# A change to a kernel

A Trainium2 kernel in raw Bass. Each change is traced through the code before it is run; then its result is given, and at the end why.

## The inputs

From the reference program:

~~~python
D_MODEL = 1024
BATCH = 1
SEQ = 512
DEPTH = 2
CHUNK = 64
N_MIXERS = 2
N_SSD_LAYERS = (DEPTH + 1) // 2
N_SWA_LAYERS = DEPTH // 2
EPS = 1e-6
D_FF = 4 * D_MODEL
SSD_HEAD_DIM = 64
SSD_INNER = (3 * D_MODEL) // 2
SSD_HEADS = SSD_INNER // SSD_HEAD_DIM
SSD_GROUPS = 4
SSD_STATE = 128
SSD_CONV = 4
SSD_GN = SSD_GROUPS * SSD_STATE
SSD_CONV_DIM = SSD_INNER + 2 * SSD_GN
SSD_IN = SSD_INNER + SSD_CONV_DIM + SSD_HEADS
SWA_HEAD_DIM = 64
SWA_Q_HEADS = D_MODEL // SWA_HEAD_DIM
SWA_KV_HEADS = 4
SWA_WINDOW = 128
SWA_WINDOW_CHUNKS = SWA_WINDOW // CHUNK
SWA_Q_WIDTH = SWA_Q_HEADS * SWA_HEAD_DIM
SWA_KV_WIDTH = SWA_KV_HEADS * SWA_HEAD_DIM
SWA_IN = SWA_Q_WIDTH + 2 * SWA_KV_WIDTH
MEM_TOKENS = 256
MEM_HEADS = 4
MEM_HEAD_DIM = 128
MEM_WIDTH = MEM_HEADS * MEM_HEAD_DIM
REL_BUCKETS = 32
REL_MAX_DIST = 128
kernel_name = "hybrid_ssd_swa_sink_memxattn_trunk"
~~~

The reference program's inputs, by name, type and shape:

~~~text
x: float32 [1, 512, 1024]
mem: float32 [1, 256, 1024]
ssd_w_in: float32 [1, 1024, 4632]
ssd_conv_w: float32 [1, 4, 2560]
ssd_conv_b: float32 [1, 2560]
ssd_dt_bias: float32 [1, 24]
ssd_A_log: float32 [1, 24]
ssd_D: float32 [1, 24]
ssd_gate_norm: float32 [1, 1536]
ssd_w_out: float32 [1, 2048, 1024]
swa_w_in: float32 [1, 1024, 2048]
swa_sinks: float32 [1, 16]
swa_w_out: float32 [1, 1536, 1024]
rel_bias: float32 [32, 16]
mem_norm: float32 [2, 1024]
w_mem_kv: float32 [2, 1024, 1024]
norm_mix_pre: float32 [2, 1024]
norm_mix_post: float32 [2, 1024]
norm_mlp_pre: float32 [2, 1024]
norm_mlp_post: float32 [2, 1024]
w_up: float32 [2, 1024, 4096]
w_down: float32 [2, 4096, 1024]
~~~

## The kernel

This version passes the check below. Parts that the changes do not touch are left out, as marked.

~~~python
import math
from contextlib import ExitStack
import numpy as np
import concourse.bass as bass
from concourse import mybir
F32 = mybir.dt.float32
F32R = mybir.dt.float32r
ALU = mybir.AluOpType
ACT = mybir.ActivationFunctionType
AX = mybir.AxisListType
P = 128
T, D, FF, M = 512, 1024, 4096, 256
KT, NT, MT = D // P, T // P, M // P
EPS = 1e-6
HD, SH, SG, SR = 64, 24, 4, 6
SI = SH * HD
XBC = SI + 2 * SG * P
TAPS = 4
C_DT, C_QM0 = SI + XBC, SI + XBC + SH
QH, KVH, CH = 16, 4, 64
NCH = T // CH
MH = 4
NBUCKET, REL = 32, 192
LOOK = 3
WARM = 14
B_GRP = (0, 3, 5, 7)
B_C = 1
B_Z = (2, 4, 6)
G_Z = 3
B_Q0, N_Q0 = 8, 8
B_MEM, N_MEM = 9, 9
B_W0, N_W0 = 13, 13
B_F0, N_F0 = 17, 15
B_KV, N_KV = 33, 27
B_QA, N_QA = 34, 28
B_QB, N_QB = 35, 29
B_Q1, N_Q1 = 36, 30
B_W1, N_W1 = 37, 31
B_F1, N_F1 = 40, 33
N_PANELS = 4 * (B_F1 + 16)
ARENA = 211968
U_AT = 93
POOL = 83456
R_RAW, R_ABS, R_E, R_1E, R_LN, R_E1, R_T, R_Q, R_DT, R_DA, R_CS, R_AFT, R_TOT, R_A = range(14)
R_SUM, R_AFTDT = R_E, R_1E
U_MEM = 8
U0 = [None, 0, 16, 24, 32]
UNITS = NT * SG
UNIT_START = (10, 12, 14, 17, 20, 22, 25, 28, 30, 33, 36, 38, 41, 44, 46, 49)
UNIT_AT = {p: v for v, p in enumerate(UNIT_START)}
# ... lines 51 to 56 stand in the diff
GATE_AT = {36: 0, 39: 1, 43: 2}
def conv_of(g):
    return (0, 2, 3, 4)[g]
def offs(v):
    return 3 * (v // NT) + v % NT
def sts(v):
    return 3 * ((v + NT) // NT - 1) + min((v + NT) % NT + 1, 3)
def decs(v):
    return 2 * (v // NT) + min(v % NT, 2)
def z_blocks_done(g):
    return B_Z[min(g, 2)] + 1
F_W0, F_F0, F_KV, F_QA, F_QB, F_Q1, F_W1, F_F1 = 13, 14, 24, 25, 26, 27, 28, 29
SLOT0 = 4 * B_QB
W_FIRST = 1
W_TURN = {6 + 2 * u: u for u in range(2 * NCH)}
W_LAST = 38
Q_FIRST = 14
Q_OUT = {14: (1, 2), 16: (3,)}
QM_OUT = {30: (0, 1, 2), 32: (3,)}
M_FIRST = (38, 39)
M_TURN = {41 + n: n for n in range(2 * MH)}
M_LAST = 50
def bucket_onehot():
    rel = np.arange(-127, 65)
    n = np.abs(rel)
    f = np.float32
    large = 8 + (np.log(np.maximum(n, 1).astype(f) / f(8)) / f(math.log(16)) * f(8)).astype(np.int32)
    bucket = np.where(rel > 0, 16, 0) + np.where(n < 8, n, np.minimum(large, 15))
    return (np.arange(NBUCKET)[:, None] == bucket[None, :]).astype(f)
def build(nc, a, out):
    ctx = ExitStack()
    with ctx:
        def sem(name):
            return ctx.enter_context(nc.semaphore(name))
        base = (nc.sbuf_base + 31) // 32 * 32
        ctx.enter_context(nc.sbuf_tensor("arena", [P, ARENA // 4], F32))
        pool = base + POOL
        at = [base]
        def put(name, shape, dt=F32, off=None):
            size = int(np.prod(shape[1:])) * 4
            where = at[0] if off is None else pool + int(off * 1024)
            assert where + size <= base + ARENA, name
            if off is None:
                at[0] += (size + 31) // 32 * 32
            return nc.alloc_sbuf_tensor_at(name, shape, dt, offset=where)
        raw = [put(f"raw{i}", [P, 2, 512]) for i in range(2)]
        whi = [put(f"whi{i}", [P, 2, 512], F32R) for i in range(4)]
        wlo = [put(f"wlo{i}", [P, 2, 512], F32R) for i in range(4)]
        ht_at = at[0]
        h = put("h", [P, NT, D])
        kv_at = at[0]
        memKT = [put(f"memKT{i}", [P, MH, M]) for i in range(2)]
        memV = [put(f"memV{i}", [P, MT, MH * P]) for i in range(2)]
        ident = put("ident", [P, P])
        upper = put("upper", [P, P])
        after = put("after", [P, P])
        ones = put("ones", [P, P])
        par = put("par", [P, 192])
        small_at = at[0]
        small = put("small", [P, 14, NT * SH])
        msum = put("msum", [P, 4, 16])
        gsum = put("gsum", [P, 2, 16])
        sink_row = put("sink_row", [P, QH])
        sinkb = put("sinkb", [P, 2, 8])
        eps = put("eps", [P, 8])
        stat = put("stat", [P, 8, 16])
        tok_rms = put("tok_rms", [P, 3, 8])
        bcast = put("bcast", [P, 3, SH])
        assert at[0] <= pool, at[0] - pool
        uhi = put("uhi", [P, KT, T], F32R, U_AT)
        ulo = put("ulo", [P, KT, T], F32R, U_AT + 16)
        x_tok = put("x_tok", [P, NT, D], F32, 24)
        xn = put("xn", [P, NT, D], F32, 40)
        par_rows = put("par_rows", [P, 2, P], F32, 60)
        rb = put("rb", [NBUCKET, QH], F32, 61)
        onehot = put("onehot", [NBUCKET, REL], F32, 61.25)
        rel_t = put("rel_t", [QH, REL], F32, 62.25)
        msq = put("msq", [P, D], F32, 64)
        zeros = put("zeros", [P, P], F32, 76)
        mem_tok = [nc.alloc_sbuf_tensor_at(f"mem_tok{t}", [P, D], F32, offset=kv_at + 4096 + 8192 * t)
# ... lines 137 to 211 left out
        N_OUT = (N_W0, N_F0 + 10, N_W1, N_F1 + 10)
        F_DOWN = (F_W0, F_F0 + 9, F_W1, F_F1 + 9)
        E_OUT = (4 * B_W0 + 8, 4 * B_F0 + 56, 4 * B_W1 + 6, 4 * B_F1 + 56)
        E_NORM = (4 * B_W0 + 16, 4 * B_F0 + 64, 4 * B_W1 + 12, 4 * B_F1 + 64)
# ... lines 216 to 234 left out
        ss0_done, bias0_done, og_done, ss1_done, root_done = (
            sem(n) for n in ("ss0_done", "bias0_done", "og_done", "ss1_done", "root_done"))
        og1_done, h_half, h_done, hs_done, hroot_done = (
            sem(n) for n in ("og1_done", "h_half", "h_done", "hs_done", "hroot_done"))
# ... lines 239 to 268 left out
        def group_ready(eng, n, p_end, b):
            if b < 3:
                eng.wait_ge(out_ready, 3 * n + b + 1)
            else:
                eng.wait_ge(panel_done, p_end)
        block = ctx.enter_context(nc.Block())
        @block.sync
        def _(sp):
# ... lines 277 to 297 left out
            def rows_behind(p):
# ... lines 299 to 301 left out
                elif p in UNIT_AT and p > 12:
                    load_rows(UNIT_AT[p])
# ... lines 304 to 317 left out
            for n in range(4):
                one[B_MEM + n] = view(a["w_mem_kv"][n // 2], 0, 2)[:, n % 2]
# ... lines 320 to 432 left out
        def _(act):
# ... lines 434 to 436 left out
            def hi(blk, q):
# ... lines 438 to 444 left out
                if isinstance(blk, int) and B_MEM <= blk < B_W0:
                    for k in range(2):
                        gain = g_mem[(blk - B_MEM) // 2][:, 2 * q + k:2 * q + k + 1]
# ... lines 448 to 468 left out
            def mem_copy(i, j, part):
                n = 2 * i + j
                if j == 0:
                    for b in (2 * part, 2 * part + 1):
                        group_ready(act, N_MEM + n, 4 * (B_MEM + n) + 4, b)
                        act.activation(memKT[i][:, b, :], G[b][:, 0:M], ACT.Copy).then_inc(bank_free[b], 1)
                else:
                    t = part
                    group_ready(act, N_MEM + n, 4 * (B_MEM + n) + 4, 2 * t + 1)
# ... lines 478 to 514 left out
            def memory_step(i, mp, mpT, yh, B, n, next_panel):
# ... lines 516 to 518 left out
                if next_panel is not None:
                    ahead(*next_panel)
# ... lines 521 to 528 left out
            def z_out(j):
                n = B_Z[j]
                act.wait_ge(xbc_done, 4 * CONV_IN[n] + 4)
                for b in range(4):
                    group_ready(act, n, 4 * n + 4, b)
# ... lines 534 to 536 left out
            def conv_out(o, n):
                for b, ch in enumerate(channels(o)):
                    group_ready(act, n, 4 * n + 4, b)
                    act.activation(xconv[o][:, b, :], G[b][:, :], ACT.Copy)
                    if o >= 1:
                        act.wait_ge(xbc_done, 4 * o + b - 3)
                    act.activation(conv[b][:, :], G[b][:, :], ACT.Identity, scale=conv_w[:, TAPS - 1, ch:ch + 1],
                                   bias=conv_b[:, ch:ch + 1]).then_inc(bank_free[b], 1)
            def conv_tanh(o, b0):
                if b0 == 2:
                    act.wait_ge(xbc_done, 4 * o + 2)
                for b in (b0, b0 + 1):
                    act.wait_ge(conv_ready, 4 * o + b + 1)
                    act.activation(tanh[b % 2][:, :], conv[b][:, :], ACT.Tanh).then_inc(x_tanh, 1)
            def unit_exp(v):
                act.wait_ge(s_seg, v + 1)
                act.activation(csrow[v % 3][:, :, :], csrow[v % 3][:, :, :], ACT.Exp).then_inc(s_exp, 1)
            def unit_turned(v):
                act.wait_ge(s_tr, v + 1)
                if v >= 2:
                    act.wait_ge(s_y, v - 1)
                act.activation(xtok[v % 2][:, :], X[0][:, :], ACT.Copy).then_inc(s_xread, 1)
            def unit_off(v):
                g, c = divmod(v, NT)
                if c == 0:
                    return
                act.wait_ge(s_off, offs(v))
                act.wait_ge(s_gated, v)
                for h in range(SR):
                    x = SH * c + SR * g + h
                    off = act.activation(yoff[:, HD * h:HD * h + HD], X[0][:, HD * h:HD * h + HD], ACT.Copy,
                                         scale=small[:, R_CS, x:x + 1])
                off.then_inc(s_offread, 1)
            def gate_square(v):
                g, c = divmod(v, NT)
                act.wait_ge(s_gated, v + 1)
                if v >= 1:
                    act.wait_ge(s_gsq, v)
                act.activation(ysq[:, :], sz_t[:, c, 384 * g:384 * g + 384], ACT.Square,
                               accum_out=gsum[:, 0, v:v + 1]).then_inc(s_gsq, 1)
            def gate_sqrt(v0, v1):
                act.wait_ge(s_gsq, v1)
                act.activation(gsum[:, 1, v0:v1], gsum[:, 0, v0:v1], ACT.Sqrt, bias=eps[:, 0:1],
                               scale=SG / SI).then_inc(gate_root, 1)
            def first_steps(blk, q):
                if (blk, q) == (0, 0):
                    for i, name in enumerate(("ssd_dt_bias", "ssd_A_log", "ssd_D")):
                        act.dma_start(bcast[:, i, :], a[name].to_broadcast([P, SH])).then_inc(bc_in, 16)
                    act.dma_start(rb[:, :], a["rel_bias"]).then_inc(rel_in, 16)
                    act.dma_start(onehot[:, :], a["onehot"]).then_inc(rel_in, 16)
                elif (blk, q) == (0, 1):
                    act.wait_ge(dtw_in, 16)
                    act.activation(dthi, dtw[:, :, :], ACT.Copy).then_inc(dthi_done, 1)
                elif (blk, q) == (1, 0):
                    act.wait_ge(dt_mm, 1)
                    act.activation(dtT[:, :], X[1][0:2 * SH, :], ACT.Copy).then_inc(dt_copied, 1)
                    act.wait_ge(bc_in, 48)
                    act.activation(small[:, R_A, 0:SH], bcast[:, 1, :], ACT.Exp).then_inc(dt_act, 1)
                    act.wait_ge(dt_dve, 2)
                    act.activation(small[:, R_E, :], small[:, R_ABS, :], ACT.Exp, scale=-1.0).then_inc(dt_act, 1)
                    act.wait_ge(dt_dve, 3)
                    act.activation(small[:, R_LN, :], small[:, R_1E, :], ACT.Ln).then_inc(dt_act, 1)
                elif (blk, q) == (1, 2):
                    act.wait_ge(cs_mm, 3)
                    act.activation(small[:, R_SUM, :], X[1][:, 0:NT * SH], ACT.Copy).then_inc(cs_raw, 1)
                    act.activation(small[:, R_CS:R_TOT + 1, :],
                                   X[1][:, 0:3 * NT * SH].rearrange("p (a n) -> p a n", a=3),
                                   ACT.Exp).then_inc(cs_exp, 1)
                elif (blk, q) == (1, 3):
                    act.wait_ge(cs_tr, 1)
                    act.activation(csT[:, :], X[2][0:NT * SH, 0:P], ACT.Copy).then_inc(cs_turned, 1)
                    act.wait_ge(cs_turned, 1)
                    act.dma_start(cs_rows.rearrange("u (h l) -> (u h) l", l=P), csT[:, :]).then_inc(cs_out, 16)
                elif (blk, q) == (2, 0):
                    act.wait_ge(rel_mm, 1)
                    act.activation(rel_t[:, :], X[3][0:QH, 256:256 + REL], ACT.Copy).then_inc(rel_sb, 1)
                elif (blk, q) == (4, 2):
                    act.wait_ge(rel_sb, 1)
                    act.dma_start(skew.rearrange("h (q r) -> h q r", r=REL),
                                  rel_t[:, :].unsqueeze(1).to_broadcast([QH, CH, REL])).then_inc(rel_out, 16)
                    act.dma_start(sink_row[:, :], a["swa_sinks"].to_broadcast([P, QH])).then_inc(sink_in, 16)
            def panel(p, next_panel=None):
                v = UNIT_AT.get(p - 3)
                if v is not None:
# ... lines 621 to 629 stand in the diff
                    gate_sqrt(8, 12)
                if next_panel is not None and p % 4 == 3:
                    mem_copy(*divmod(p // 4 - B_MEM, 2), 0)
                v = UNIT_AT.get(p - 1)
                if v is not None:
                    unit_off(v)
                v = UNIT_AT.get(p)
                ahead_of_hi = v is not None and v % NT == 0
                if ahead_of_hi:
                    unit_turned(v)
                if next_panel is not None:
                    i, j = divmod(p // 4 - B_MEM, 2)
                    ahead(*next_panel)
                    if p % 4 == 3:
                        mem_copy(i, j, 1)
# ... lines 645 to 651 stand in the diff
            for blk in range(B_W0):
                o = CONV_IN.get(blk)
                for q in range(4):
                    if blk < B_MEM:
                        ahead(blk, (q,))
                    first_steps(blk, q)
                    if o is not None and q in (1, 2):
                        conv_tanh(o, 2 * q - 2)
                    panel(4 * blk + q, None if blk < B_MEM else (blk, (q,)))
                if blk in B_Z:
                    z_out(B_Z.index(blk))
                elif blk < B_Q0:
                    conv_out(CONV_IN[blk + 1], blk)
                elif blk == B_Q0:
                    act.wait_ge(xbc_done, 20)
                    for b in range(4):
                        group_ready(act, N_Q0, 4 * B_Q0 + 4, b)
                        act.activation(qmT0[:, b, :], G[b][:, :], ACT.Copy,
                                       scale=float(P) ** -0.5).then_inc(bank_free[b], 1)
            def mixer_out_panel(q):
                todo = (B_W0 + q // 4, (q % 4,))
                if q == 0:
                    ahead(*todo)
                    todo = None
                    panel(4 * B_W0)
                    gate_sqrt(12, 16)
                    act.wait_ge(rel_out, 16)
                    memory_exp(0, mp0, BM, 0)
                for b in range(4):
                    n = MA_STEP.get((4 * B_W0 + q, b))
                    if n is not None:
                        memory_step(0, mp0, mpT0, ymhi0, BM, n, todo)
                        todo = None
                    f = Y0_SLOT.get((4 * B_W0 + q, b))
                    if f is not None and f >= 9:
                        y0_hi(f)
                if todo is not None:
                    ahead(*todo)
                if q == 6:
                    memory_out(0, ymhi0, BM, MH - 1)
            def bias_rows():
                act.wait_ge(ma_s, 2 * MH)
                act.wait_ge(rel_out, 16)
                rowsv = skew[:, CH - 1:CH - 1 + CH * (REL - 1)].rearrange("(r s) (q n) -> s q r n", s=2, n=REL - 1)
                for s in range(2):
                    act.dma_start(bias[CH * s:CH * s + CH, :, :], rowsv[s][:, :, 0:P]).then_inc(bias_in, 16)
            def first_squares(m, src):
                for t in range(NT):
                    if m % 2 == 0:
                        group_ready(act, N_OUT[m], E_OUT[m], t)
                    else:
                        act.wait_ge(bank_free[t], F_DOWN[m] + 1)
                    if t >= 1:
                        act.wait_ge(ss0_done, 4 * m + t)
                    act.activation(junk[:, 0:512], src(t), ACT.Square,
                                   accum_out=stat[:, 0, 4 * m + t:4 * m + t + 1]).then_inc(ss0_done, 1)
            def norm_out(m, t):
                c = 4 * m + t
                group_ready(act, N_OUT[m] + 1, E_NORM[m], t)
                if t == 0:
                    act.wait_ge(ss0_done, 4 * m + 4)
                act.activation(junk[:, 0:512], X[t][:, :], ACT.Square,
                               accum_out=stat[:, 2, c:c + 1]).then_inc(ss1_done, 1)
                act.wait_ge(ss1_done, c + 1)
                act.wait_ge(bias0_done, m + 1)
                act.activation(stat[:, 3, c:c + 1], stat[:, 2, c:c + 1], ACT.Sqrt, bias=stat[:, 1, c:c + 1],
                               scale=1.0 / D).then_inc(root_done, 1)
            def norm_in(m, t):
                c = 4 * m + t
                act.wait_ge(h_done, c + 1)
                act.activation(junk[:, :], h[:, t, :], ACT.Square,
                               accum_out=stat[:, 5, c:c + 1]).then_inc(hs_done, 1)
                act.wait_ge(hs_done, c + 1)
                act.activation(stat[:, 6, c:c + 1], stat[:, 5, c:c + 1], ACT.Sqrt, bias=eps[:, 0:1],
                               scale=1.0 / D).then_inc(hroot_done, 1)
            def u_hi(m, t):
                act.wait_ge(u_tr, 4 * m + t + 1)
                for x in range(2):
                    act.activation(uhi[:, :, P * t + 64 * x:P * t + 64 * x + 64],
                                   U_BANK[t][x][:, :].rearrange("p (k n) -> p k n", k=KT),
# ... lines 732 to 764 left out
            def mlp(i, f0, blk):
# ... lines 766 to 792 left out
                for f in range(2):
# ... lines 794 to 798 left out
                    if f == 0:
                        for t in range(NT):
                            group_ready(act, n, 4 * b0 + 8, t)
# ... lines 802 to 841 left out
            def queries(n, blk, j, b):
                group_ready(act, n, 4 * blk + 4, b)
# ... lines 844 to 849 left out
            def memory_queries(b):
                group_ready(act, N_Q1, 4 * B_Q1 + 4, b)
                act.activation(qmT1[:, b, :], G[b][:, :], ACT.Copy,
                               scale=float(P) ** -0.5).then_inc(bank_free[b], 1)
            def attention_panel(blk, q):
# ... lines 855 to 859 left out
                for slot in range(first, first + 4):
                    u = W_TURN.get(slot)
# ... lines 862 to 872 left out
                    for b in Q_OUT.get(slot, ()):
                        queries(N_QB, B_QB, 1, b)
                    for b in QM_OUT.get(slot, ()):
# ... lines 876 to 880 left out
                    n = M_TURN.get(slot)
# ... lines 882 to 899 left out
        def _(dve):
# ... lines 901 to 905 left out
            def lo(blk, q):
# ... lines 907 to 909 left out
                if isinstance(blk, int) and B_MEM <= blk < B_W0:
                    for k in range(2):
                        gain = g_mem[(blk - B_MEM) // 2][:, 2 * q + k:2 * q + k + 1]
# ... lines 913 to 961 left out
                token_norm(NT + t, mem_tok[t][:, :], mem_tok[t][:, :])
            n_dt = [0]
            def dt_link(ins):
                n_dt[0] += 1
                ins.then_inc(dt_dve, 1)
                dve.wait_ge(dt_dve, n_dt[0])
            def row(r):
                return small[:, r, :]
            def by_tile(r):
                return small[:, r, :].rearrange("p (t h) -> p t h", t=NT)
            def head_row(v, n=NT):
                return v.unsqueeze(1).to_broadcast([P, n, SH])
            def softplus():
                dve.wait_ge(dt_tr, 1)
                dve.wait_ge(bc_in, 48)
                dt_link(dve.tensor_tensor(by_tile(R_RAW), X[1][:, 0:NT * SH].rearrange("p (t h) -> p t h", t=NT),
                                          head_row(bcast[:, 0, :]), ALU.add))
                dt_link(dve.scalar_tensor_tensor(out=row(R_ABS), in0=row(R_RAW), scalar=-1.0, in1=row(R_RAW),
                                                 op0=ALU.mult, op1=ALU.max))
                dve.wait_ge(dt_act, 2)
                dt_link(dve.tensor_scalar(row(R_1E), row(R_E), 1.0, None, ALU.add))
                dt_link(dve.tensor_scalar(row(R_E1), row(R_1E), 1.0, None, ALU.subtract))
                dt_link(dve.scalar_tensor_tensor(out=row(R_T), in0=row(R_E1), scalar=0.0, in1=row(R_E),
                                                 op0=ALU.is_equal, op1=ALU.mult))
                dt_link(dve.tensor_scalar(row(R_E1), row(R_E1), 1e-30, None, ALU.max))
                dt_link(dve.reciprocal(row(R_Q), row(R_E1)))
                dt_link(dve.tensor_tensor(row(R_Q), row(R_Q), row(R_E), ALU.mult))
                dve.wait_ge(dt_act, 3)
                dt_link(dve.tensor_tensor(row(R_Q), row(R_Q), row(R_LN), ALU.mult))
                dt_link(dve.tensor_tensor(row(R_Q), row(R_Q), row(R_T), ALU.add))
                dt_link(dve.scalar_tensor_tensor(out=row(R_DT), in0=row(R_RAW), scalar=0.0, in1=row(R_Q),
                                                 op0=ALU.max, op1=ALU.add))
                dt_link(dve.scalar_tensor_tensor(out=by_tile(R_DA), in0=by_tile(R_DT), scalar=-1.0,
                                                 in1=head_row(small[:, R_A, 0:SH]), op0=ALU.mult, op1=ALU.mult))
            def maxima(i, B, n):
                j = 2 * n
                dve.wait_ge(ma_s, 8 * i + n + 1)
                link(dve.tensor_reduce(msum[:, 0, j:j + 2], B[n % 2][:, :].rearrange("p (t n) -> p t n", t=2),
                                       AX.X, ALU.max))
                dve.tensor_scalar(msum[:, 1, j:j + 2], msum[:, 0, j:j + 2], -1.0, None, ALU.mult).then_inc(ma_neg, 1)
            def memory_lo(i, yh, yl, B, h):
                dve.wait_ge(ma_hi, 4 * i + h + 1)
                dve.tensor_tensor(yl[:, h, :], B[3][:, :], yh[:, h, :].bitcast(F32), ALU.subtract).then_inc(ma_lo, 1)
            def memory_step(i, mp, yh, yl, B, n, next_panel):
                h, tp = divmod(n, 2)
                j = 2 * n
                if n + 1 < 2 * MH:
                    maxima(i, B, n + 1)
                dve.wait_ge(ma_exp, 16 * i + 2 * n + 2)
                link(dve.reciprocal(msum[:, 3, j:j + 2], msum[:, 2, j:j + 2]))
                dve.tensor_tensor(mp[tp][:, :, :], mp[tp][:, :, :],
                                  msum[:, 3, j:j + 2].unsqueeze(2).to_broadcast([P, 2, M]), ALU.mult).then_inc(ma_p, 1)
                if next_panel is not None:
                    ahead(*next_panel)
                if tp == 1 and h >= 1:
                    memory_lo(i, yh, yl, B, h - 1)
            def z_out(j, banks):
                for b in banks:
                    dve.wait_ge(z_tanh, 4 * j + b + 1)
                    dve.scalar_tensor_tensor(out=sz[:, b, j, :], in0=tanh[b % 2][:, :], scalar=1.0,
                                             in1=G[b][:, :], op0=ALU.add, op1=ALU.mult).then_inc(bank_free[b], 1)
            def convolve_pair(o, b0, n):
                for b in (b0, b0 + 1):
                    dve.wait_ge(bank_free[b], n + 1)
                for x, w in enumerate((2, 1, 0)):
                    for b in (b0, b0 + 1):
                        ch = channels(o)[b]
                        if x > 0:
                            dve.wait_ge(conv_step, 8 * o + 2 * b0 + 2 * x + b - b0 - 1)
                        c = conv[b][:, TAPS - 1 - w:]
                        dve.scalar_tensor_tensor(out=c, in0=xconv[o][:, b, 0:T - (TAPS - 1 - w)],
                                                 scalar=conv_w[:, w, ch:ch + 1], in1=c, op0=ALU.mult,
                                                 op1=ALU.add).then_inc(conv_ready if w == 0 else conv_step, 1)
            def silu_pair(o, b0):
                for b in (b0, b0 + 1):
                    dve.wait_ge(x_tanh, 4 * o + b + 1)
                    dve.scalar_tensor_tensor(out=xconv[o][:, b, :], in0=tanh[b % 2][:, :], scalar=1.0,
                                             in1=conv[b][:, :], op0=ALU.add, op1=ALU.mult).then_inc(xbc_done, 1)
            def unit_masked(v):
                if v >= 1:
# ... lines 1042 to 1048 stand in the diff
                    dve.wait_ge(s_m, v)
                dve.wait_ge(s_di, g + 1)
                for h in range(SR):
                    x = SH * c + SR * g + h
# ... lines 1053 to 1058 stand in the diff
                                  ALU.mult).then_inc(s_m, 1)
            def unit_state(v):
                g, c = divmod(v, NT)
                if c == NT - 1:
                    return
                new = X[2][:, 0:384].rearrange("p (h d) -> p h d", d=HD)
                dve.wait_ge(s_st, sts(v))
                if c == 0:
                    if g > 0:
                        dve.wait_ge(s_off, offs(v - 1))
                    dve.tensor_copy(state[:, :, :], new).then_inc(s_state, 1)
                else:
                    dve.wait_ge(s_decayed, decs(v))
                    dve.tensor_tensor(state[:, :, :], new, state[:, :, :], ALU.add).then_inc(s_state, 1)
            def unit_gate(v):
                g, c = divmod(v, NT)
                zv = sz_t[:, c, 384 * g:384 * g + 384]
                y = X[1][:, 0:384]
                dve.wait_ge(bank_free[c], z_blocks_done(g))
                dve.wait_ge(s_y, v + 1)
                if c > 0:
                    dve.wait_ge(s_offread, offs(v))
                    dve.wait_ge(s_gated, v)
                    link(dve.tensor_tensor(yacc[:, :], y, yoff[:, :], ALU.add))
                    y = yacc[:, :]
                dve.scalar_tensor_tensor(out=zv, in0=y, scalar=0.5, in1=zv, op0=ALU.mult,
                                         op1=ALU.mult).then_inc(s_gated, 1)
            def gate_scale(g, n=0):
                if g != 1:
                    v0, v1 = {0: (0, 8), 2: (8, 12), 3: (12, 16)}[g]
                    dve.wait_ge(gate_root, max(g, 1))
                    link(dve.reciprocal(gsum[:, 1, v0:v1], gsum[:, 1, v0:v1]))
                for c in range(NT):
                    v = NT * g + c
                    zv = sz_t[:, c, 384 * g:384 * g + 384]
                    dve.tensor_scalar(zv, zv, gsum[:, 1, v:v + 1], None, ALU.mult).then_inc(gate_done, 1)
            def y0_lo(f):
                dve.wait_ge(y_hi, f + 1)
                dve.scalar_tensor_tensor(out=y0lo[f][:, :], in0=X[3][:, :], scalar=g_gate[:, f:f + 1],
                                         in1=y0hi[f][:, :].bitcast(F32), op0=ALU.mult,
                                         op1=ALU.subtract).then_inc(y_lo, 1)
            def first_steps(blk, q):
                if (blk, q) == (0, 1):
                    dve.wait_ge(dthi_done, 1)
                    dve.tensor_tensor(dtlo, dtw[:, :, :], dthi.bitcast(F32), ALU.subtract).then_inc(dtlo_done, 1)
                    dve.tensor_tensor(pair[:, :], ident[0:2 * SH, 0:SH], ident[0:2 * SH, SH:2 * SH],
                                      ALU.add).then_inc(pair_done, 1)
                elif (blk, q) == (1, 0):
                    softplus()
                elif (blk, q) == (1, 3):
                    dve.wait_ge(cs_exp, 1)
                    dve.tensor_tensor(row(R_AFTDT), row(R_AFT), row(R_DT), ALU.mult).then_inc(aftdt_done, 1)
            def panel(p, next_panel=None, silu=None):
                f = Y0_SLOT.get((p, 0))
                if f is not None and f < 9:
                    y0_lo(f)
# ... lines 1115 to 1122 stand in the diff
                    z_out(B_Z.index(p // 4), (0, 1))
                if v is not None:
                    unit_state(v)
                v = UNIT_AT.get(p - 2)
                if v is not None:
                    unit_gate(v)
# ... lines 1129 to 1141 stand in the diff
                    if blk < B_MEM:
                        ahead(blk, (q,))
                    first_steps(blk, q)
                    if o is not None:
                        if q < 2:
                            convolve_pair(o, 2 * q, blk - 1)
                        if q == 1:
                            silu_pair(o, 0)
                    panel(4 * blk + q, None if blk < B_MEM else (blk, (q,)),
                          (o, 2) if o is not None and q == 2 else None)
                if blk in B_Z:
                    z_out(B_Z.index(blk), (2, 3))
            def mixer_out_panel(q):
                todo = (B_W0 + q // 4, (q % 4,))
                if q == 0:
                    ahead(*todo)
                    todo = None
                    panel(4 * B_W0)
                    maxima(0, BM, 0)
                    gate_scale(3)
                for b in range(4):
                    n = MA_STEP.get((4 * B_W0 + q, b))
                    f = Y0_LO.get((4 * B_W0 + q, b))
                    if n is not None:
                        memory_step(0, mp0, ymhi0, ymlo0, BM, n, todo if f is None else None)
                        if f is None:
                            todo = None
                    if f is not None and f >= 9:
                        y0_lo(f)
                        if todo is not None:
                            ahead(*todo)
                            todo = None
                if todo is not None:
                    ahead(*todo)
                if q == 6:
                    memory_lo(0, ymhi0, ymlo0, BM, MH - 1)
            def first_bias(m):
                dve.wait_ge(ss0_done, 4 * m + 4)
                dve.tensor_scalar(stat[:, 1, 4 * m:4 * m + 4], stat[:, 0, 4 * m:4 * m + 4], 1.0 / D, EPS,
# ... lines 1181 to 1187 stand in the diff
            def add_out(m, t):
                c = 4 * m + t
                dve.wait_ge(root_done, c + 1)
                link(dve.reciprocal(stat[:, 4, c:c + 1], stat[:, 3, c:c + 1]))
                if m % 2 == 0:
                    dve.wait_ge(bank_free[t], F_DOWN[m] + 1)
                else:
                    dve.wait_ge(og_done, 4 * (m // 2) + t + 1)
                if m == 0:
                    dve.wait_ge(h_in, 16 * NT)
                dve.scalar_tensor_tensor(out=h[:, t, 0:512], in0=o0[:, t, :], scalar=stat[:, 4, c:c + 1],
                                         in1=h[:, t, 0:512], op0=ALU.mult, op1=ALU.add).then_inc(h_half, 1)
                dve.wait_ge(og1_done, c + 1)
                dve.scalar_tensor_tensor(out=h[:, t, 512:1024], in0=og[t % 2][:, :], scalar=stat[:, 4, c:c + 1],
                                         in1=h[:, t, 512:1024], op0=ALU.mult, op1=ALU.add).then_inc(h_done, 1)
            def scaled(m, t):
                c = 4 * m + t
                dve.wait_ge(hroot_done, c + 1)
                link(dve.reciprocal(stat[:, 7, c:c + 1], stat[:, 6, c:c + 1]))
                dve.wait_ge(u_tr, c)
                dve.wait_ge(g_pre_in, 16 * (m + 1))
                dve.wait_ge(h_done, c + 1)
                dve.scalar_tensor_tensor(out=u_tok[:, :], in0=h[:, t, :], scalar=stat[:, 7, c:c + 1], in1=g_pre[:, :],
                                         op0=ALU.mult, op1=ALU.mult).then_inc(u_tok_done, 1)
            def u_lo(m, t):
                for x in range(2):
                    at = (slice(None), slice(None), slice(P * t + 64 * x, P * t + 64 * x + 64))
                    dve.wait_ge(uhi_ready, U0[m + 2] + 2 * t + x + 1)
                    dve.tensor_tensor(ulo[at], U_BANK[t][x][:, :].rearrange("p (k n) -> p k n", k=KT),
                                      uhi[at].bitcast(F32), ALU.subtract).then_inc(ulo_ready, 1)
            def boundary(m, nb):
                gained(m, 0)
                add_out(m, 0)
                scaled(m, 0)
                gained(m, 1)
                add_out(m, 1)
                scaled(m, 1)
                gained(m, 2)
                u_lo(m, 0)
                lo(nb, 0)
                u_lo(m, 1)
                add_out(m, 2)
                lo(nb, 1)
                gained(m, 3)
                add_out(m, 3)
                lo(nb, 2)
                scaled(m, 2)
                lo(nb, 3)
                scaled(m, 3)
                u_lo(m, 2)
                u_lo(m, 3)
            def out_proj(blk, pan, m, nb):
                for q in range(pan):
                    if m == 0:
                        mixer_out_panel(q)
                    else:
                        attention_panel(blk + q // 4, q % 4)
                dve.wait_ge(g_post_in, 16 * (m + 1))
                for t in range(NT):
                    dve.wait_ge(ss0_done, 4 * m + t + 1)
                    dve.tensor_tensor(o0[:, t, :], G[t][:, :], g_post[:, 0:512], ALU.mult).then_inc(bank_free[t], 1)
                first_bias(m)
                for x in range(pan, 2 * pan - 3):
                    ahead(blk + x // 4, (x % 4,))
                boundary(m, nb)
            def mlp(i, f0, blk):
                def half_relu(b, src):
                    return dve.tensor_scalar(og[b % 2][:, 0:256], src, 0.0, None, ALU.max)
                def half_hid_lo(x, b):
                    dve.wait_ge(hhi_done, 36 * i + 4 * x + b + 1)
                    at = (slice(None), 0, b, slice(256 * x, 256 * x + 256))
                    dve.tensor_tensor(hidlo[at], sq[b % 2][:, 0:256], hidhi[at].bitcast(F32),
                                      ALU.subtract).then_inc(half_lo if x == 0 else hid_done, 1)
                for b in range(4):
                    dve.wait_ge(half_ready, 8 * i + 2 * (b // 2) + 2)
                    half_relu(b, G[2 + b // 2][:, 256 * (b % 2):256 * (b % 2) + 256]).then_inc(bank_free[b], 1)
                    if b >= 1:
                        half_hid_lo(0, b - 1)
                half_hid_lo(0, 3)
                ahead(blk, (1, 2, 3))
# ... lines 1268 to 1276 left out
                def up(f, j):
                    ahead(blk + 8 * f + j)
                    c = 36 * i + 16 * f + 4 * j + 4
                    def relu(b):
                        group_ready(dve, N_F[i] + 6 * f + j, 4 * (blk + 8 * f + j) + 4, b)
# ... lines 1282 to 1292 left out
                for f in range(2):
# ... lines 1294 to 1301 left out
                    else:
                        for t in range(NT):
                            group_ready(dve, n, 4 * b0 + 8, t)
# ... lines 1305 to 1325 left out
            def queries(n, blk, j, b):
                group_ready(dve, n, 4 * blk + 4, b)
# ... lines 1328 to 1378 left out
            def attention_panel(blk, q):
# ... lines 1380 to 1384 left out
                for slot in range(first, first + 4):
# ... lines 1386 to 1388 left out
                    u = W_TURN.get(slot)
# ... lines 1390 to 1405 left out
                    n = M_TURN.get(slot)
# ... lines 1407 to 1423 left out
        def _(pe):
# ... lines 1425 to 1722 left out
            def behind_block(blk):
                def after_bank(q, b):
# ... lines 1725 to 1729 left out
                    if (p, b) in Y0_SLOT:
                        y0_tile(Y0_SLOT[p, b])
                    if b == 1:
                        v = UNIT_AT.get(p - 1)
                        if v is not None:
                            from_state(v)
                        v = UNIT_AT.get(p - 2)
                        if v is not None:
                            outputs(v)
                    elif b == 2:
                        v = UNIT_AT.get(p - 1)
                        if v is not None:
                            to_state(v)
                        v = UNIT_AT.get(p)
                        if v is not None:
                            turn(v)
                    elif b == 3:
                        v = UNIT_AT.get(p)
# ... lines 1748 to 1752 left out
            for blk in range(B_W0):
# ... lines 1754 to 1757 left out
                else:
                    form = x_still_mem(mhi, mlo) if (blk - B_MEM) % 2 else weights_still(mem_of)
# ... lines 1760 to 1771 left out
            def y0_behind(q, b):
# ... lines 1773 to 1781 left out
                n = MA_STEP.get((p, b))
# ... lines 1783 to 1788 left out
                if (p, b) in Y0_SLOT:
                    y0_tile(Y0_SLOT[p, b])
# ... lines 1791 to 1863 left out
            def attention_behind(blk):
                def after_bank(q, b):
# ... lines 1866 to 1870 left out
                    u = W_TURN.get(slot)
# ... lines 1872 to 1886 left out
                    n = M_TURN.get(slot)
# ... lines 1888 to 1931 left out
~~~

## The check

Each version is built for the chip and then run in the instruction-level simulator with its race detector on. The run must end, and the outputs must be finite and agree with the reference within bounds. A version can fail by a data race, a semaphore race, a deadlock, NaN or inf, wrong values, a read of memory that it has not written, or a refusal by the build. The simulator fills memory that was never written with NaN and refuses most reads of bytes that still belong to an earlier tile. The race detector takes semaphore waits and drains, with what follows from them, as order. Queue order serves between TensorE's matmuls and transposes, except in the row-tile case below; on another engine it does not order a compute instruction's write after an earlier compute instruction's read, whatever the distance. It also counts as data races, when nothing orders them, two engines on one PSUM bank and 32-partition quadrant, reads included; two matmuls from different row tiles of one tiling mode into one bank and quadrant; and two Pool instructions in which different Q7 cores both read or both write the same 16 partitions, the cores being counted from each operand's start partition. A wait on an engine's compute instruction covers its earlier compute instructions. Most reads of SBUF or PSUM bytes last written under another tensor's name are refused, padding included.

## Change 1, to the kernel above

~~~diff
--- before.py
+++ after.py
@@ -51,6 +51,7 @@
 CONV_IN = {1: 0, 2: 1, 4: 2, 6: 3, 8: 4}
 MEM_AT = {29 + r: r for r in range(4)}
 Y0_SLOT = {(44 + f, 0): f for f in range(9)} | {(53, 1): 9, (53, 3): 10, (54, 1): 11}
+Y0_PANEL = {44 + f: f for f in range(9)}
 Y0_LO = Y0_SLOT | {(54, 0): 10}
 del Y0_LO[53, 3]
 MA_STEP = {(53, 1): 0, (54, 0): 1, (54, 3): 2, (55, 2): 3, (56, 1): 4, (57, 0): 5, (57, 2): 6, (58, 0): 7}
@@ -621,9 +622,10 @@
                     gate_square(v)
                 if p in MEM_AT:
                     mem_hi(MEM_AT[p])
-                f = Y0_SLOT.get((p, 0))
-                if f is not None and f < 9:
-                    y0_hi(f)
+                if p in Y0_PANEL:
+                    y0_hi(Y0_PANEL[p])
+                    if p - 1 in UNIT_AT:
+                        unit_exp(UNIT_AT[p - 1])
                 if p == 35:
                     gate_sqrt(0, 8)
                 elif p == 42:
@@ -645,7 +647,8 @@
                 if v is not None:
                     if not ahead_of_hi:
                         unit_turned(v)
-                    unit_exp(v)
+                    if p + 1 not in Y0_PANEL:
+                        unit_exp(v)
             def y0_hi(f):
                 act.wait_ge(y_tr, f + 1)
                 act.activation(y0hi[f][:, :], X[3][:, :], ACT.Copy, scale=g_gate[:, f:f + 1]).then_inc(y_hi, 1)
@@ -1042,7 +1045,7 @@
                     dve.wait_ge(s_k, v)
                 dve.wait_ge(s_cb, v + 1)
                 dve.tensor_tensor(CBm[:, :], X[2][:, 384:512], upper[:, :], ALU.mult).then_inc(s_cbm, 1)
-            def unit_within(v):
+            def unit_segments(v):
                 g, c = divmod(v, NT)
                 dve.wait_ge(s_cbm, v + 1)
                 if v >= 1:
@@ -1053,6 +1056,7 @@
                     k = dve.scalar_tensor_tensor(out=Kseg[:, h, :], in0=CBm[:, :], scalar=small[:, R_DT, x:x + 1],
                                                  in1=DI[:, h, :], op0=ALU.mult, op1=ALU.add)
                 k.then_inc(s_k, 1)
+            def unit_decayed(v):
                 dve.wait_ge(s_k, v + 1)
                 dve.wait_ge(s_exp, v + 1)
                 dve.tensor_tensor(csrow[v % 3][:, :, :], csrow[v % 3][:, :, :], Kseg[:, :, :],
@@ -1115,8 +1119,10 @@
                 if p in MEM_AT:
                     mem_lo(MEM_AT[p])
                 v = UNIT_AT.get(p - 1)
-                if v is not None:
-                    unit_within(v)
+                if v is not None and p <= 4 * B_MEM:
+                    unit_segments(v)
+                if v is not None and (p <= 4 * B_MEM or v % NT):
+                    unit_decayed(v)
                 if silu is not None:
                     silu_pair(*silu)
                 if p % 4 == 3 and p // 4 in B_Z:
@@ -1129,13 +1135,14 @@
                 if p in GATE_AT:
                     gate_scale(GATE_AT[p])
                 v = UNIT_AT.get(p)
-                ahead_of_lo = next_panel is not None and v is not None and v % NT == 0
-                if ahead_of_lo:
+                if v is not None:
                     unit_masked(v)
+                if v is not None and next_panel is not None:
+                    unit_segments(v)
+                    if v % NT == 0:
+                        unit_decayed(v)
                 if next_panel is not None:
                     ahead(*next_panel)
-                if v is not None and not ahead_of_lo:
-                    unit_masked(v)
             for blk in range(B_W0):
                 o = CONV_IN.get(blk)
                 for q in range(4):
@@ -1181,7 +1188,10 @@
                                   ALU.mult, ALU.add).then_inc(bias0_done, 1)
             def gained(m, t):
                 c = 4 * m + t
-                dve.wait_ge(ss1_done, c + 1)
+                if m == 3:
+                    group_ready(dve, N_OUT[m] + 1, E_NORM[m], t)
+                else:
+                    dve.wait_ge(ss1_done, c + 1)
                 if c >= 2:
                     dve.wait_ge(h_done, c - 1)
                 dve.tensor_tensor(og[t % 2][:, :], X[t][:, :], g_post[:, 512:1024], ALU.mult).then_inc(og1_done, 1)
~~~

### Trace

1. The diff, hunk by hunk.
- Hunk 1: adds `Y0_PANEL = {44..52: 0..8}`, the same pairs as `Y0_SLOT[(p, 0)]` with f < 9.
- Hunks 2, 3 (ScalarE `panel`): `unit_exp(v)` moves to the next panel, behind `y0_hi`, when p + 1 is in 44..52. Touches `csrow`, `s_seg`, `s_exp`.
- Hunks 4, 5: `unit_within` splits into `unit_segments` (`Kseg`, `s_cbm`, `s_m`, `s_di`, `s_k`) and `unit_decayed` (`csrow`, `s_k`, `s_exp`, `s_m`).
- Hunks 6, 7 (VectorE `panel`): new call places for these two and for `unit_masked`.
- Hunk 8: `gained(3, t)` waits by `group_ready` instead of `ss1_done`. Touches PSUM `X[t]`, `og`, `out_ready`, `panel_done`.

2. Coverage on VectorE. `4 * B_MEM` = 36, and `next_panel` is None for blk < 9, so for p < 36. Units 0..9 start at 10..33, units 10..15 at 36, 38, 41, 44, 46, 49.
- v = 9 (start 33): at p = 34 ≤ 36 both halves run, as before.
- v = 10 (start 36): blk = 9, `next_panel` set, `unit_segments(10)` at p = 36. At p = 37 the first condition fails; 10 % 4 = 2, so `unit_decayed(10)` runs.
- v = 11: segments at 38, decayed at 39.
- v = 12 (start 41): 12 % 4 = 0, both at p = 41; at p = 42 neither.
- v = 13, 14, 15: segments at 44, 46, 49; decayed at 45, 47, 50.
No unit starts at 35, so p = 36 doubles nothing. Each of `s_cbm`, `s_k`, `s_m` rises once per unit, in order of v.

3. `Kseg` and `CBm` on VectorE. Does `unit_segments(v)` overwrite `Kseg` under the previous read? It holds `dve.wait_ge(s_m, v)`, and `unit_decayed(v - 1)` is issued earlier: v = 11 at 38 follows decayed(10) at 37; v = 12 at 41 follows decayed(11) at 39; v = 14 at 46 follows 45. The `CBm` write holds `dve.wait_ge(s_k, v)`, and its read `dve.wait_ge(s_cbm, v + 1)`. Both are closed by those waits.

4. `unit_exp` on ScalarE. p + 1 in 44..52 means p in 43..51, so v = 13, 14, 15 (44, 46, 49) move to 45, 47, 50, where `p - 1 in UNIT_AT` holds and p is in `Y0_PANEL`. v = 12 at 41 stays. `s_exp` still counts 1..16 in order. The reader `unit_decayed` keeps `dve.wait_ge(s_exp, v + 1)`, so the data order on `csrow` survives the move.

5. Can v = 12 deadlock at p = 41? VectorE now runs masked(12), segments(12), decayed(12) before `ahead(10, (1,))`. Decayed(12) needs `s_exp` ≥ 13. ScalarE at p = 41 issues `unit_turned(12)`, `ahead`, then `unit_exp(12)`, which needs `s_seg` ≥ 13. ScalarE's `unit_turned(12)` stood ahead of its `hi` already. The producer of `s_seg`, the waits in `hi`, and the TensorE steps at b == 3 are left out, so a cycle cannot be shown. For v = 10, 11, 13..15, masked and segments now precede `lo`; they need `s_cb` ≥ v + 1 from TensorE, whose lines are also left out. For v = 13 at p = 45, `y0_lo(1)` waits `y_hi` ≥ 2, then decayed(13) waits `s_exp` ≥ 14; ScalarE issues `y0_hi(1)` then `unit_exp(13)`, the same order. No cycle appears in the printed lines.

6. `gained` for m = 3. c = 12 + t. The removed wait is `dve.wait_ge(ss1_done, c + 1)`. Its producer in `norm_out`:
`act.activation(junk[:, 0:512], X[t][:, :], ACT.Square, accum_out=...).then_inc(ss1_done, 1)`.
So it did two things: it carried the TensorE order through ScalarE's `group_ready(act, N_OUT[m] + 1, E_NORM[m], t)`, and it placed VectorE's read of `X[t]` after ScalarE's read.

7. The TensorE order is kept. N_OUT[3] = 33 + 10 = 43, so n = 44: for t = 0, 1, 2 the wait is `out_ready` ≥ 133, 134, 135; for t = 3, `panel_done` ≥ E_NORM[3] = 160 + 64 = 224 = N_PANELS = 4 × 56. These are the very values ScalarE waits for, so they are reachable, and the read of `X[t]` follows the matmuls.

8. Does another wait order the two reads of `X[t]`? `X` is PSUM: TensorE results are read from it (`dt_mm`, `cs_mm`, `s_tr`). Both engines read `X[t][:, :]`, all four quadrants of one bank.
- The remaining wait is `dve.wait_ge(h_done, c - 1)`, and `h_done` is incremented by VectorE itself. For t = 0 it is `h_done` ≥ 11, which belongs to m = 2.
- Earlier VectorE waits in `add_out(3, t')` are `root_done` ≥ 13 + t', which covers ScalarE's Square of `X[t']` (through `act.wait_ge(ss1_done, c + 1)`). `gained(3, t)` is then ordered only when `add_out(3, t)` precedes it. That cannot hold: `add_out` waits `og1_done` ≥ c + 1, incremented by `gained(3, t)`; but its `root_done` wait comes first, so only a call order add_out(t) before gained(t) would give it, and that order would hang.
- `first_bias` waits `ss0_done` ≥ 16, raised by `first_squares`. `norm_out(3, 0)` itself waits `ss0_done` ≥ 16 before its Square, so that Square comes after and is not covered.
- `scaled` waits `hroot_done`, which for tile t follows `h_done` ≥ c + 1 and so follows `gained(3, t)`.
The call site for m = 3 is left out. For t = 0, though, nothing printed lets VectorE learn that `ss1_done` reached 13.

9. The reverse order: does ScalarE's Square wait for `og1_done`? `norm_out` holds only `group_ready`, `ss0_done` before it; `bias0_done` comes after the Square. Neither read waits on the other, and both are released by `out_ready` ≥ 133. The Trainium skill, "PSUM — Partial Sum Buffer", states that two different engines on one bank and quadrant raise a collision error, ScalarE read with VectorE read included, and that colliding readers can get wrong data. The check counts this pair as a data race, reads included.

10. Remaining places. `og[t % 2]` reuse keeps `h_done` ≥ c − 1; `stat` columns are untouched. For m = 0, 1, 2 `gained` is unchanged. No new buffer, operand or space; `Y0_PANEL` is plain Python, so the build has nothing new to refuse.

11. Weighing. The mixer reordering closes on its printed waits; a deadlock there, at p = 41, would come earlier in the run but rests on omitted lines and is only possible. The unordered pair on `X[0]` at m = 3, ScalarE's Square against VectorE's `tensor_tensor` in `gained`, follows from printed lines and holds on every schedule. The forecast is a data race, a PSUM bank conflict in the last norm.

Verdict before the run: it fails with a data race (chance of passing: 7 in 100).

### Result

The version failed with a data race.

~~~text
PsumBankConflict: PSUM bank conflict (core 0): DVE READ(X0) and the earlier Activation READ(X0) both use PSUM bank 4, partitions 0-31, and nothing orders them: the earlier instruction is Activation instruction #941 and engine DVE is only synchronized with Activation instructions through #940.
Prior Instruction I-3151 : ACT Activation wait:S[ss0_done]>=16 out=[dt.float32@junk_159_set:[[1024, 128], [1, 512]], dt.float32@stat_75_set+44:[[128, 128], [1, 1]]] in=[dt.float32@X0_set:[[512, 128], [1, 512]], 0, 1, 0] func=ActivationFunctionType.Square  update:S[ss1_done]++1
Current Instruction I-5438 : DVE TensorTensor wait:S[h_done]>=11 out=[dt.float32@og0_160_set:[[512, 128], [1, 512]]] in=[dt.float32@X0_set:[[512, 128], [1, 512]], dt.float32@g_post_155_set+512:[[1024, 128], [1, 512]]] op=AluOpType.mult  update:S[og1_done]++1
~~~

## Trying a fix

Steps 6, 8 and 9 found it: with m == 3, `gained(3, 0)` waits only `out_ready` and `h_done` >= 11, so VectorE knows ScalarE through #940 while the Square of `X0` is #941. The repair must restore the `ss1_done` >= c + 1 wait for m = 3, which covers all four tiles; no other wait can supply it.

~~~diff
--- before.py
+++ after.py
@@ -1189,8 +1189,5 @@
             def gained(m, t):
                 c = 4 * m + t
-                if m == 3:
-                    group_ready(dve, N_OUT[m] + 1, E_NORM[m], t)
-                else:
-                    dve.wait_ge(ss1_done, c + 1)
+                dve.wait_ge(ss1_done, c + 1)
                 if c >= 2:
                     dve.wait_ge(h_done, c - 1)
~~~

With `ss1_done` >= c + 1 back, VectorE reads `X[t]` only after ScalarE's Square of it, and that Square already follows the matmuls, so both orders hold as in the passing version. `norm_out` waits for nothing of `gained` at the same tile, so no new cycle arises. The moved mixer steps ran before the last norm without a reported fault, which leaves only a late fault hidden behind this one as a small risk. Chance of passing: 95 in 100.

The patched version passed the check.

The run confirms that the restored `dve.wait_ge(ss1_done, c + 1)` closes the fault with the reordered mixer steps kept; the patched version was not run on a chip. The patch cures it and gives up the last hunk. "no other wait can supply it" is false: `root_done` ≥ c + 1 would also cover the Square, since the Sqrt that raises it waits for `ss1_done` ≥ c + 1.

## Why change 1 failed

The rule comes from the Trainium skill, "PSUM — Partial Sum Buffer": two engines may not use one bank and quadrant at once, read against read included. Before the change, `dve.wait_ge(ss1_done, c + 1)` protected these lines, because the Square itself increments `ss1_done`. A chip would be harmed whenever the reads overlap: that page reports a collision error and wrong read data (not run here).

The trace in hindsight. Steps 6 and 9, with step 8's conclusion for t = 0, decided it and hold: the removed wait also kept the two reads of `X[t]` apart. Step 8 rested on the left-out call site for m = 3 and inferred that `X` is PSUM; the message confirms both for t = 0. Its "ordered only when `add_out(3, t)` precedes it" is not shown for t ≥ 1, where ScalarE's call order is left out: a wait for a later ScalarE instruction, made for another tile, would cover the Square too. Step 11's "follows from printed lines" is too strong for the same reason as step 8, since the call site for m = 3 is not printed. Step 5 left a deadlock at p = 41 open on omitted lines. The patched version keeps that reordering and ends in the simulator, so the check finds no second fault there.

To carry over. When a wait on another engine's semaphore ahead of a PSUM read or write is removed or replaced by a wait on a third engine, check whether that other engine reads or writes the same bank and quadrant. The old wait may have been what kept the two accesses apart.
